# A change to a kernel

A Trainium2 kernel in raw Bass. Each change is traced through the code before it is run; then its result is given, and at the end why.

## The inputs

From the reference program:

~~~python
D_MODEL = 1024
BATCH = 1
SEQ = 512
DEPTH = 2
CHUNK = 64
N_META = 16
N_A_LAYERS = DEPTH // 2
N_B_LAYERS = DEPTH - N_A_LAYERS
S5_GROUP = 16
S5_GROUPS = D_MODEL // S5_GROUP
S5_STATE = 64
S5_MIN_STEP = 1e-3
S5_MAX_STEP = 1e-1
N_HEADS = 16
N_KV_HEADS = 4
HEAD_DIM = 64
GQ = N_HEADS // N_KV_HEADS
WINDOW = 128
WINDOW_CHUNKS = WINDOW // CHUNK
FFN_DIM = 2816
CONV_WIDTH = 3
RMS_EPS = 1e-6
NEG_INF = -1e30
kernel_name = 'yoco_s5_swa_sink_convffn_meta'
_drawn_inputs = setup_inputs
def setup_inputs(seed: int = 0) -> dict:
    key = jax.random.key(seed)
    ks = jax.random.split(key, 24)
    nrm = jax.random.normal
    f32 = jnp.float32
    D, F, G, P, Hc = D_MODEL, FFN_DIM, S5_GROUPS, S5_STATE, S5_GROUP
    qd, kvd = N_HEADS * HEAD_DIM, 2 * N_KV_HEADS * HEAD_DIM
    n_idx = jnp.arange(P, dtype=f32)
    return {
        'x': nrm(ks[0], (BATCH, SEQ, D), f32),
        'meta': nrm(ks[1], (N_META, D), f32),
        's5_norm': 1.0 + 0.02 * nrm(ks[2], (N_A_LAYERS, D), f32),
        's5_lambda_re': -0.5 + 0.01 * nrm(ks[3], (N_A_LAYERS, G, P), f32),
        's5_lambda_im': math.pi * n_idx + 0.01 * nrm(ks[4], (N_A_LAYERS, G, P), f32),
        's5_log_step': jax.random.uniform(ks[5], (N_A_LAYERS, G), f32, math.log(S5_MIN_STEP), math.log(S5_MAX_STEP)),
        's5_b_re': nrm(ks[6], (N_A_LAYERS, G, P, Hc), f32) * (2 * Hc) ** -0.5,
        's5_b_im': nrm(ks[7], (N_A_LAYERS, G, P, Hc), f32) * (2 * Hc) ** -0.5,
        's5_c_re': nrm(ks[8], (N_A_LAYERS, G, Hc, P), f32) * (2 * P) ** -0.5,
        's5_c_im': nrm(ks[9], (N_A_LAYERS, G, Hc, P), f32) * (2 * P) ** -0.5,
        's5_d': nrm(ks[10], (N_A_LAYERS, D), f32),
        's5_w_glu': nrm(ks[11], (N_A_LAYERS, D, 2 * D), f32) * D ** -0.5,
        'kv_norm': 1.0 + 0.02 * nrm(ks[12], (D,), f32),
        'w_kv': nrm(ks[13], (D, kvd), f32) * D ** -0.5,
        'attn_norm': 1.0 + 0.02 * nrm(ks[14], (N_B_LAYERS, D), f32),
        'w_q': nrm(ks[15], (N_B_LAYERS, D, qd), f32) * D ** -0.5,
        'sinks': 0.5 * nrm(ks[16], (N_B_LAYERS, N_HEADS), f32),
        'w_o': nrm(ks[17], (N_B_LAYERS, qd, D), f32) * qd ** -0.5,
        'ffn_norm': 1.0 + 0.02 * nrm(ks[18], (DEPTH, D), f32),
        'ffn_w_up': nrm(ks[19], (DEPTH, D, 2 * F), f32) * D ** -0.5,
        'ffn_conv': nrm(ks[20], (DEPTH, CONV_WIDTH, 2 * F), f32) * CONV_WIDTH ** -0.5,
        'ffn_w_down': nrm(ks[21], (DEPTH, F, D), f32) * F ** -0.5,
        'final_norm': 1.0 + 0.02 * nrm(ks[22], (D,), f32),
    }
def setup_inputs(seed=0):
    import zlib
    import numpy as np
    out = dict(_drawn_inputs(seed))
    spreads = {}
    factors = {'s5_norm': 5.671,
     's5_lambda_re': 8.0,
     's5_b_re': 2.898,
     's5_b_im': 2.92,
     's5_c_re': 2.888,
     's5_c_im': 2.876,
     'kv_norm': 8.0,
     'attn_norm': 8.0,
     'sinks': 4.288,
     'ffn_norm': 2.784,
     'final_norm': 2.825}
    for name, (base, spread) in spreads.items():
        noise = np.random.default_rng([zlib.crc32(name.encode()), seed]).standard_normal(out[name].shape)
        drawn = base * np.exp(spread * noise) if base else spread * noise
        out[name] = __import__('jax').numpy.asarray(drawn.astype(out[name].dtype))
    for name, factor in factors.items():
        out[name] = (out[name] * factor).astype(out[name].dtype)
    return out
~~~

## The kernel

This version passes the check below. Parts that the changes do not touch are left out, as marked.

~~~python
from contextlib import ExitStack
import numpy as np
import concourse.bass as bass
from concourse import mybir
F32 = mybir.dt.float32
F32R = mybir.dt.float32r
I32 = mybir.dt.int32
ACT = mybir.ActivationFunctionType
ALU = mybir.AluOpType
AX = mybir.AxisListType
P = 128
D = 1024
SEQ = 512
META = 16
L = SEQ + META
HALF = L // 2
KD = D // P
# ... lines 18 to 20 left out
G, S, HC = 64, 64, 16
T = 8
NC = L // T
# ... lines 24 to 27 left out
CH = 64
NCH = SEQ // CH
NQ = NCH + 1
BAND = 2 * CH
KEYS = BAND + META
HD = 64
HEADS = 16
KVH = 4
# ... lines 36 to 40 left out
S_GLU = 0
S_UP0 = S_GLU + 2 * KD
S_DN0 = S_UP0 + 2 * KF
S_KV = S_DN0 + 2 * KD
S_Q = S_KV + 4
# ... lines 46 to 50 left out
class Chain:
    def __init__(self, eng, sem):
        self.eng, self.sem, self.base, self.moving, self.k = eng, sem, 0, None, 0
    def did(self, ins):
        self.k += 1
        ins.then_inc(self.sem, 1)
# ... lines 57 to 60 left out
    def wait(self, value):
        self.eng.wait_ge(self.sem, value)
    def sync(self):
        self.eng.wait_ge(self.sem, self.value())
# ... lines 65 to 67 left out
    def loop(self, i, per):
        self.base, self.k = self.base + self.k - per, 0
        self.moving = self.eng.snap(i * per)
    def leave(self, n, per):
        assert self.k == per, (self.k, per)
        self.base, self.k, self.moving = self.base + per * (n + 1), 0, None
def trunk(nc, x, meta, s5_norm, s5_lambda_re, s5_lambda_im, s5_log_step, s5_b_re, s5_b_im, s5_c_re, s5_c_im,
          s5_d, s5_w_glu, kv_norm, w_kv, attn_norm, w_q, sinks, w_o, ffn_norm, ffn_w_up, ffn_conv, ffn_w_down,
          final_norm, out, k_scratch, v_scratch, dump=None, upto="end"):
    order = ["s5", "glu", "up0", "dn0", "attn", "up1", "dn1", "end"]
# ... lines 78 to 80 left out
    def at(name, col, cols, dtype=F32):
# ... lines 82 to 108 left out
    gain = lambda g: gains[:, g * KD:(g + 1) * KD]
    G_FFN = [0, 3]
# ... lines 111 to 119 left out
    xa_hi = tiles(za.put("xa_hi", KD * L, F32R), KD)
# ... lines 121 to 125 left out
    def tile_of(t, m, a=0, b=L):
        return t[:, m, a:b] if isinstance(m, int) else t[:, bass.ds(m, 1), a:b].rearrange("p a n -> p (a n)")
    def column(t, m):
        return t[:, m:m + 1] if isinstance(m, int) else t[:, bass.ds(m, 1)]
# ... lines 130 to 193 left out
    dist = zc.put("dist", NQ * KEYS)[:].rearrange("p (n j) -> p n j", n=NQ)
    vcur = zc.put("vcur", NCH * HD)[:].rearrange("p (n d) -> p n d", n=NCH)
    zc = Zone(Z_C + 3 * L + 2 * L, 2 * (L + 2) + 2 * L + L)
    mneg = tiles(zc.put("mneg", 2 * NQ), 2)
    den = tiles(zc.put("den", 2 * NQ), 2)
    esnk = tiles(zc.put("esnk", 2 * NQ), 2)
    rden = tiles(zc.put("rden", 2 * NQ), 2)
    dint = zc.put("dint", KEYS * NQ, I32)
# ... lines 202 to 206 left out
    kvt = tiles(zb.put("kvt", 4 * L), 4)
    vtok = zb.put("vtok", 5 * 2 * P)[:].rearrange("p (n c) -> p n c", n=5)
    za = Zone(Z_A, 2 * KD * L)
    qt = za.put("qt", 2 * NQ * P)[:].rearrange("p (e n x f) -> p e n x f", e=2, n=NQ, x=2)
    kcur = za.put("kcur", NQ * KEYS)[:].rearrange("p (n j) -> p n j", n=NQ)
    prob = za.put("prob", 2 * NQ * KEYS)[:].rearrange("p (b n j) -> p b n j", b=2, n=NQ)
    probm = za.put("probm", 2 * NQ * META)[:].rearrange("p (b n j) -> p b n j", b=2, n=NQ)
    pt = za.put("pt", NQ * P)[:].rearrange("p (n q) -> p n q", n=NQ)
# ... lines 215 to 225 left out
    with ctx:
        sem = lambda name: ctx.enter_context(nc.semaphore(name))
# ... lines 228 to 230 left out
        raw_landed = [sem("raw_landed0"), sem("raw_landed1")]
        hi_done, lo_done, slab_used = sem("hi_done"), sem("lo_done"), sem("slab_used")
        act_chain, dve_chain, pool_chain = sem("act_chain"), sem("dve_chain"), sem("pool_chain")
        consts_set, x_in, par_in, rows_in, b_in, c_in, g5_in, d_in, xt_in = (
            sem(n) for n in ("consts_set", "x_in", "par_in", "rows_in", "b_in", "c_in", "g5_in", "d_in", "xt_in"))
        angles_ready, sincos_ready, par_ready, ssq5_ready, rst5_ready, xn_ready = (
            sem(n) for n in ("angles_ready", "sincos_ready", "par_ready", "ssq5_ready", "rst5_ready", "xn_ready"))
        s5_full = sem("s5_full")
        s5_free = [sem(f"s5_free{n}") for n in range(4)]
        lpow_ready, cpow_ready, dskip_ready, toep_zero = (
            sem(n) for n in ("lpow_ready", "cpow_ready", "dskip_ready", "toep_zero"))
        win_t_ready, kern_d_ready = (sem(n) for n in ("win_t_ready", "kern_d_ready"))
        bpad_ready, zpad_zero, zpad_ready, zpad_used = (
            sem(n) for n in ("bpad_ready", "zpad_zero", "zpad_ready", "zpad_used"))
        toep_in = [sem(f"toep_in{b}") for b in range(4)]
        glu_x_hi = sem("glu_x_hi")
        glu_sig, glu_mul, ubuf_zero = sem("glu_sig"), sem("glu_mul"), sem("ubuf_zero")
        RES = ("glu", "dn0", "o", "dn1")
        h_done, sq_done, acc_zero, acc_done, x_hi_done, x_lo_done = (
            {p: sem(f"{n}_{p}") for p in RES} for n in ("h_done", "sq_done", "acc_zero", "acc_done", "x_hi_done",
                                                        "x_lo_done"))
        stat_full, stat_read, rinv_ready = (
            {p: sem(f"{n}_{p}") for p in ("glu", "dn0", "o")} for n in ("stat_full", "stat_read", "rinv_ready"))
        UPS = ("up0", "up1")
        up_evicted, tap_done, conv_gate, silu_done, act_done, act_hi_done, act_lo_done = (
# ... lines 256 to 263 stand in the diff
        pt_full, pt_copied, pv_done, ao_hi_done, ao_lo_done = (
            sem(n) for n in ("pt_full", "pt_copied", "pv_done", "ao_hi_done", "ao_lo_done"))
        hg_done, ot_full, ot_copied, fin_full, fin_rms, fin_rinv, scaled_act, scaled_dve, written = (
            sem(n) for n in ("hg_done", "ot_full", "ot_copied", "fin_full", "fin_rms", "fin_rinv", "scaled_act",
                             "scaled_dve", "written"))
        block = ctx.enter_context(nc.Block())
        fills = ["par", "c0", "c1"] + [f"u{b}" for b in range(8)]
        for b in range(8):
            fills += [f"w{b}", f"v{b}"] + [f"g{b // 2}"] * (b % 2 == 0)
            fills += [f"y{b - 2}"] * (b >= 2) + [f"t{b - 3}"] * (b >= 3)
        fills += ["y6", "t5", "y7", "t6", "h0", "h1", "h2", "h3", "t7", "h4", "h5", "h6", "h7"]
        fill_of = {name: n for n, name in enumerate(fills)}
        fslot = lambda name: slot[fill_of[name] % 4]
        N_FILLS = [len([n for n in range(len(fills)) if n % 4 == k]) for k in range(4)]
# ... lines 278 to 285 left out
        def _(sp):
            dma = sp.dma_start
            dma(pm["lr"][0:PAIRS, :], s5_lambda_re[0].rearrange("(q t) s -> q (t s)", t=2)).then_inc(par_in, 16)
            dma(pm["li"][0:PAIRS, :], s5_lambda_im[0].rearrange("(q t) s -> q (t s)", t=2)).then_inc(par_in, 16)
            dma(lst[0:PAIRS, :], s5_log_step[0].rearrange("(q t) -> q t", t=2)).then_inc(par_in, 16)
            dma(xc[0:2, :], meta.rearrange("(c t) d -> c (t d)", t=T)).then_inc(x_in, 16)
            dma(xc[2:NC, :], x[0].rearrange("(c t) d -> c (t d)", t=T)).then_inc(x_in, 16)
            for t in range(T):
                dma(g5row[0:G, t * HC:(t + 1) * HC], s5_norm[0].rearrange("(g h) -> g h", g=G)).then_inc(g5_in, 16)
            for n, g in enumerate((ffn_norm[0], kv_norm, attn_norm[0], ffn_norm[1], final_norm)):
                dma(grow[n * KD:(n + 1) * KD, :], g.rearrange("(k p) -> k p", p=P)).then_inc(rows_in, 16)
            dma(crow[0:4 * KF, :].rearrange("q (r p) -> q r p", r=3),
                ffn_conv.rearrange("l t (m p) -> (l t m) p", p=P).rearrange("(r q) p -> q r p", r=3)
                ).then_inc(rows_in, 16)
            dma(sinkrow[:, :], sinks[0].partition_broadcast(P)).then_inc(rows_in, 16)
            for r, b in enumerate((s5_b_re, s5_b_im)):
                dma(braw[r], b[0].rearrange("(q t) s h -> (t s) q h", t=2)).then_inc(b_in, 16)
            for r, c in enumerate((s5_c_re, s5_c_im)):
                for t in range(2):
                    dma(craw[r][:, :, t, :],
                        c[0].rearrange("g h s -> (g h) s").rearrange("(r q) s -> q r s", r=KD)).then_inc(c_in, 16)
            for g2 in range(2):
                dma(drow[g2 * HC:(g2 + 1) * HC], s5_d[0].rearrange("(q g h) -> g q h", g=2, h=HC)[g2].partition_broadcast(HC)
                    ).then_inc(d_in, 16)
            sp.wait_ge(toep_zero, 1)
            for b in range(4):
                sp.wait_ge(kern_d_ready, b + 1)
                for t in range(T):
                    for g2 in range(2):
                        dma(toep[t * HC:(t + 1) * HC, 16 * b:16 * (b + 1), t * HC:TH].rearrange(
                                "p (q g) c -> p q g c", g=2)[:, :, g2],
                            kern[g2 * HC:(g2 + 1) * HC, b % 2, :, 0:TH - t * HC]).then_inc(toep_in[b], 16)
            def load(buf, src, nk, split):
                if split is not None:
                    sp.wait_ge(hi_done, split)
                    sp.wait_ge(lo_done, split)
                dma(raw[:, buf, 0:nk * P].rearrange("p (k c) -> p k c", k=nk), src).then_inc(raw_landed[buf], 16)
            sp.wait_ge(win_t_ready, 8)
            load(0, glu_v[:, :, 0:P], KD, None)
            load(1, glu_v[:, :, D:D + P], KD, None)
            full_wait(sp, "y3")
            dma(xt[:, :].rearrange("p (n d) -> p n d", n=4), x[0].rearrange("(n p) d -> p n d", p=P)).then_inc(xt_in, 16)
            dma(xt_meta[0:META, :], meta).then_inc(xt_in, 16)
            load(0, glu_v[:, :, P:2 * P], KD, 1)
            load(1, glu_v[:, :, D + P:D + 2 * P], KD, 2)
            def two_streams(w, start, turns, other, base):
                with sp.Fori(start, turns) as i:
                    cols = [sp.snap(i * (2 * P) + c) for c in (0, other, P, other + P)]
                    split = [sp.snap(i * 4 + (base + n - 1)) for n in range(4)]
                    for n in range(4):
                        load(n % 2, w[:, :, bass.ds(cols[n], P)], KD, split[n])
            def down(w, base):
                with sp.Fori(0, KD) as i:
                    col = sp.snap(i * P)
                    split = [sp.snap(i * 2 + (base + n - 1)) for n in range(2)]
                    for n in range(2):
                        load(n, w[:, n * KS:(n + 1) * KS, bass.ds(col, P)], KS, split[n])
            def one_stream(w, tiles, base):
                with sp.Fori(0, tiles // 2) as i:
                    cols = [sp.snap(i * (2 * P) + n * P) for n in range(2)]
                    split = [sp.snap(i * 2 + (base + n - 1)) for n in range(2)]
                    for n in range(2):
                        load(n, w[:, :, bass.ds(cols[n], P)], KD, split[n])
            two_streams(glu_v, 1, KD // 2, D, S_GLU)
            if runs("up0"):
                two_streams(up_v[0], 0, KF // 2, FFN, S_UP0)
            if runs("dn0"):
                down(dn_v[0], S_DN0)
            if runs("attn"):
                one_stream(kv_v, 4, S_KV)
                for n in range(2):
# ... lines 357 to 369 stand in the diff
                    for half in range(2):
                        rows = slice(half * CH, (half + 1) * CH)
                        dma(kcur[rows, 1:NCH, 0:CH],
                            kj[:, META:L - CH].rearrange("d (n f) -> d n f", f=CH)).then_inc(k_in, 16)
                        dma(kcur[rows, 0:NCH, CH:BAND],
# ... lines 375 to 380 stand in the diff
                    dma(vcur[0:CH, 1:NCH, :], vj[META:L - CH, :].rearrange("(n f) d -> f n d", f=CH)).then_inc(v_in, 16)
# ... lines 382 to 388 stand in the diff
                    cols = [sp.snap(j * (2 * P) + n * P) for n in range(2)]
# ... lines 390 to 396 stand in the diff
            if runs("dn1"):
                down(dn_v[1], S_DN1)
                for n in range(4):
                    sp.wait_ge((scaled_act, scaled_dve)[n % 2], n // 2 + 1)
                    dma(out[0, n * P:(n + 1) * P, :], otok[:, n, :]).then_inc(written, 16)
                sp.wait_ge(written, 64)
            if dump is not None:
                ahead = {"glu": (up_v[0], KD), "up0": (dn_v[0], KS), "dn0": (kv_v, KD), "attn": (up_v[1], KD), "up1": (dn_v[1], KS)}
                if upto in ahead:
                    w, nk = ahead[upto]
                    load(0, w[:, 0:nk, 0:P], nk, {"glu": S_UP0, "up0": S_DN0, "dn0": S_KV, "attn": S_UP1, "up1": S_DN1}[upto] - 1)
                last = [p for p in RES if runs({"glu": "glu", "dn0": "dn0", "o": "attn", "dn1": "dn1"}[p])][-1]
                sp.wait_ge(h_done[last], KD)
                dma(dump, h).then_inc(written, 16)
                sp.wait_ge(written, 16 if upto != "end" and upto != "dn1" else 80)
        @block.scalar
        def _(act):
            chain = Chain(act, act_chain)
            run = nc.scalar.activation
            def split(s, buf, raw_count, nk):
                act.wait_ge(raw_landed[buf], raw_count)
                act.wait_ge(slab_used, s - 1)
                run(w_hi[:, buf, 0:nk * P], raw[:, buf, 0:nk * P], ACT.Copy).then_inc(hi_done, 1)
            def landed(buf, s):
                return 8 * (s - buf) + 16
            def split_at(base, m, per, q, nk):
                buf = (base + q) % 2
                split(m * per + (base + q), buf, m * (8 * per) + landed(buf, base + q), nk)
            act.wait_ge(angles_ready, 1)
            run(pm["s"][0:PAIRS, :], pm["a"][0:PAIRS, :], ACT.Sin)
            run(pm["c"][0:PAIRS, :], pm["b"][0:PAIRS, :], ACT.Sin).then_inc(sincos_ready, 1)
# ... lines 428 to 430 left out
            for t in range(T):
                if t >= 2:
                    chain.wait(chain.value() - 1)
                chain.did(run(junk[:, (t % 2) * D:(t % 2 + 1) * D], xc[0:NC, t * D:(t + 1) * D], ACT.Square,
                              accum_out=ssq5[0:NC, t:t + 1]))
            chain.sync()
            run(ssq5[0:NC, :], ssq5[0:NC, :], ACT.Sqrt, scale=1.0 / D, bias=eps[0:NC, :]).then_inc(ssq5_ready, 1)
            act.wait_ge(rst5_ready, 1)
            for t in range(T):
                run(xn[0:NC, :, t, :], xc[0:NC, t * D:(t + 1) * D].rearrange("c (g h) -> c g h", g=G), ACT.Copy,
                    scale=rst5[0:NC, t:t + 1]).then_inc(xn_ready, 1)
            for r in range(2):
                name = f"c{r}"
                full_wait(act, name)
                for t in range(2):
                    part = slice(t * S, (t + 1) * S)
                    ins = run(cpow[r][part, :, 0, :].rearrange("p (b x) h -> p b x h", b=2),
                              fslot(name)[part, :, :].rearrange("p b (x t h) -> p b x t h", t=2, h=HC)[:, :, :, t, :],
                              ACT.Copy, scale=(1.0, -1.0)[r])
                frees(ins, name)
            def input_map(b):
                name = f"w{b}"
                full_wait(act, name)
                frees(run(win[:, b % 2].rearrange("p r q s -> p r (q s)"), fslot(name)[:, :, :], ACT.Copy), name)
            def kernels(b):
# ... lines 456 to 459 left out
                frees(run(kern[0:2 * HC, b % 2].rearrange("p (a q) c -> p a (q c)", a=2), fslot(name)[0:2 * HC, :, :],
                          ACT.Copy), name)
            def gelu(k):
# ... lines 463 to 466 left out
                for half in range(2):
                    ins = run(gy[0:NC, k % 2].rearrange("c t (b g h) -> c b g t h", b=2, h=HC)[:, half],
                              fslot(name)[0:NC, half, :].rearrange("p (g t h) -> p g t h", g=4, t=T),
                              ACT.Gelu_apprx_tanh)
                frees(ins, name)
            def glu_operand(k):
                name = f"t{k}"
                full_wait(act, name)
                for half in range(2):
                    ins = run(xa_hi[:, k, :].rearrange("p (c b t) -> p b t c", b=2, t=T // 2)[:, half],
                              fslot(name)[:, half, 0:4 * NC].rearrange("p (t c) -> p t c", t=4), ACT.Copy)
                ins.then_inc(glu_x_hi, 1)
            def stream(k):
                name = f"h{k}"
                full_wait(act, name)
                run(h[:, k, 0:META + 2 * P], fslot(name)[:, 0, 0:META + 2 * P], ACT.Copy)
                frees(run(h[:, k, META + 2 * P:L], fslot(name)[:, 1, 0:2 * P], ACT.Copy), name)
# ... lines 484 to 498 left out
            run(w_hi[:, 0, 0:KD * P], raw[:, 0, 0:KD * P], ACT.Copy).then_inc(hi_done, 1)
# ... lines 500 to 504 left out
            def residual(p, m, par, g):
                act.wait_ge(h_done[p], m + 1)
                if not isinstance(m, int) or m >= 2:
                    act.wait_ge(acc_done[p], m - 1)
                run(sq[:, par, :], tile_of(h, m), ACT.Square).then_inc(sq_done[p], 1)
                if g is not None:
                    mi = m if isinstance(m, int) else act.snap(m)
                    run(tile_of(xa_hi, mi), tile_of(h, mi), ACT.Copy, scale=column(gain(g), mi)
                        ).then_inc(x_hi_done[p], 1)
            def rms(p):
                act.wait_ge(stat_full[p], 1)
                run(halves(rinv[:, :]), acc_of(3), ACT.Sqrt, scale=1.0 / D, bias=eps[:, :]).then_inc(stat_read[p], 1)
            def gate(m, par):
                act.wait_ge(slab_used, m * 2 + (S_GLU + 2))
                if not isinstance(m, int) or m >= 2:
                    act.wait_ge(h_done["glu"], m - 1)
                run(halves(sig[:, par, :]), acc_of(2 * par + 1), ACT.Sigmoid).then_inc(glu_sig, 1)
            def glu_tile(m, par, nxt=KD):
                if isinstance(m, int) and m == 0:
                    act.wait_ge(raw_landed[1], 16)
                    run(w_hi[:, 1, 0:KD * P], raw[:, 1, 0:KD * P], ACT.Copy).then_inc(hi_done, 1)
                else:
                    split_at(S_GLU, m, 2, 1, KD)
                    gate(m - 1, 1 - par)
                    residual("glu", m - 1, 1 - par, None)
                split_at(S_GLU, m, 2, 2, nxt)
            glu_tile(0, 0)
            glu_tile(1, 1)
            with act.Fori(1, KD // 2) as i:
# ... lines 534 to 540 stand in the diff
                    if not isinstance(m, int) or m >= 1:
                        act.wait_ge(act_done[p], m)
                    w = column(cw[:, l, 2, :], q * KF + m if isinstance(m, int) else act.snap(m + q * KF))
                    run(cbuf[:, q, :], ubuf[:, q, 2:L + 2], ACT.Copy, scale=w).then_inc(tap_done[p], 1)
                def gate_tile(m):
                    tap(0, m)
                    act.wait_ge(conv_gate[p], m + 1)
                    run(cbuf[:, 0, :], cbuf[:, 0, :], ACT.Silu).then_inc(silu_done[p], 1)
                def val_tile(m):
                    tap(1, m)
                    act.wait_ge(act_done[p], m + 1)
                    run(tile_of(act_hi, m), abuf[:, :], ACT.Copy).then_inc(act_hi_done[p], 1)
                def tile(m, n2):
                    split_at(base, m, 2, 1, KD)
                    if isinstance(m, int) and m == 0:
                        rms(before)
                    else:
                        val_tile(m - 1 if isinstance(m, int) else act.snap(m - 1))
                    split_at(base, m, 2, 2, n2)
                    gate_tile(m)
                tile(0, KD)
                tile(1, KD)
                with act.Fori(1, KF // 2 - 1) as i:
                    for e in range(2):
                        tile(act.snap(i * 2 + e), KD)
                tile(KF - 2, KD)
                tile(KF - 1, KS)
                val_tile(KF - 1)
            def down(p, base, g, nxt):
                def tile(m, par, n2):
# ... lines 571 to 577 stand in the diff
                    if n2:
                        split_at(base, m, 2, 2, n2)
                    if p == "dn1" and not (isinstance(m, int) and m == 0):
                        out_copy(m - 1 if isinstance(m, int) else act.snap(m - 1), 1 - par)
                tile(0, 0, KS)
                tile(1, 1, KS)
                with act.Fori(1, KD // 2 - 1) as i:
                    for e in range(2):
                        tile(act.snap(i * 2 + e), e, KS)
                tile(KD - 2, 0, KS)
                tile(KD - 1, 1, nxt)
                residual(p, KD - 1, 1, g)
                if p == "dn1":
                    out_copy(KD - 1, 1)
            def out_copy(m, par):
                act.wait_ge(ot_full, m + 1)
                o = otok[:, :, m * P:(m + 1) * P] if isinstance(m, int) else otok[:, :, bass.ds(act.snap(m * P), P)]
                run(o, slot[2 + par][:, 0, :].rearrange("p (n c) -> p n c", n=4), ACT.Copy).then_inc(ot_copied, 1)
            def attention():
                split_at(S_KV, 0, 2, 1, KD)
                rms("dn0")
                split_at(S_KV, 1, 2, 0, KD)
                for k in range(KD):
                    run(xq_hi[:, k, :], h[:, k, :], ACT.Copy, scale=gain(G_ATT)[:, k:k + 1]).then_inc(xq_hi_done, 1)
                split_at(S_KV, 1, 2, 1, KD)
                split_at(S_Q, 0, 2, 0, KD)
                act.wait_ge(v_full, 1)
                run(vtok[:, 0:4, :].rearrange("p n (a c) -> p a n c", a=2),
                    slot[2][:, :, :].rearrange("p a (n c) -> p a n c", n=4), ACT.Copy).then_inc(v_copied, 1)
                run(vtok[0:META, 4, :], slot[3][0:META, 0, 0:2 * P], ACT.Copy).then_inc(v_copied, 1)
                split_at(S_Q, 0, 2, 1, KD)
                def heads(j, hp, par, ahead):
                    for t in range(GRP):
                        three = slice(GRP * t, GRP * (t + 1))
                        act.wait_ge(m_ready, hp * GRP + (t + 1))
                        for n in range(GRP * t, GRP * (t + 1)):
                            if n == GRP * t + 1:
                                run(esnk[:, par, three], mneg[:, par, three], ACT.Exp, bias=column(sink, hp))
                            ins = run(prob[:, par, n, :], prob[:, par, n, :], ACT.Exp, bias=mneg[:, par, n:n + 1],
                                      accum_out=den[:, par, n:n + 1])
                        ins.then_inc(exp_done, 1)
                    if ahead:
                        split_at(S_Q, j, 2, 2 + par, KD)
                    act.wait_ge(pv_done, hp + 1)
                    run(tile_of(ao_hi, hp, META, L), slot[2][:, 1, :], ACT.Copy)
                    run(tile_of(ao_hi, hp, 0, META), slot[3][:, 0, 0:META], ACT.Copy).then_inc(ao_hi_done, 1)
# ... lines 624 to 627 left out
                        heads(j, act.snap(j * 2 + e), e, True)
                heads(KVH - 1, HP - 2, 0, True)
                heads(KVH - 1, HP - 1, 1, False)
                def o_tile(m, par):
                    if isinstance(m, int):
                        split(S_O + m + 1, 1 - par, landed(1 - par, S_O + m + 1), KD)
                    else:
                        split(m + (S_O + 1), 1 - par, m * 8 + landed(1 - par, S_O + 1), KD)
                    if not (isinstance(m, int) and m == 0):
                        residual("o", m - 1 if isinstance(m, int) else act.snap(m - 1), 1 - par, G_FFN[1])
                o_tile(0, 0)
                o_tile(1, 1)
                with act.Fori(1, KD // 2) as i:
                    for e in range(2):
# ... lines 642 to 651 stand in the diff
            if runs("attn"):
                attention()
            if runs("up1"):
                up("up1", 1, S_UP1, "o", KS)
            if runs("dn1"):
                down("dn1", S_DN1, None, 0)
                act.wait_ge(fin_full, 1)
                run(rinv[:, 0:4], slot[3][:, 1, 0:4], ACT.Sqrt, scale=1.0 / D, bias=eps[:, :]).then_inc(fin_rms, 1)
                act.wait_ge(fin_rinv, 1)
                for n in (0, 2):
                    run(otok[:, n, :], otok[:, n, :], ACT.Copy, scale=rinv[:, n:n + 1]).then_inc(scaled_act, 1)
        @block.tensor
        def _(pe):
# ... lines 665 to 752 left out
            def stream(k):
                ps = begin(f"h{k}")
                tr(ps[:, 0, 0:META], xt_meta[0:META, k * P:(k + 1) * P], ident[0:META, 0:META])
                for n in range(4):
                    col = (META, META + P, 0, P)[n]
# ... lines 758 to 782 left out
            def slab(s, buf, dst, x_hi, x_lo, k0=0, nk=KD, opens=True, closes=True, ready=None, cut=HALF):
                pe.wait_ge(hi_done, s + 1)
                pe.wait_ge(lo_done, s + 1)
                for k in range(nk):
                    if ready is not None:
                        ready(k)
                    for n, (w, xx) in enumerate(((w_hi, x_hi), (w_hi, x_lo), (w_lo, x_hi))):
                        for half, (a, b) in enumerate(((0, cut), (cut, L))):
                            ins = mm(slot[dst][:, half, 0:b - a], w[:, buf, k * P:(k + 1) * P], xx[:, k0 + k, a:b],
                                     start=opens and k == 0 and n == 0, stop=closes and k == nk - 1 and n == 2)
                ins.then_inc(slab_used, 1)
            def operand_ready(p):
                def ready(k):
                    pe.wait_ge(x_hi_done[p], k + 1)
                    pe.wait_ge(x_lo_done[p], k + 1)
                return ready
            def statistics(p):
                pe.wait_ge(acc_done[p], KD)
                for half in range(2):
                    ins = mm(slot[3][:, half, 0:HALF], ones[:, :], acc[:, half * HALF:(half + 1) * HALF],
                             start=True, stop=True)
                ins.then_inc(stat_full[p], 1)
# ... lines 805 to 807 left out
            def glu_pair(m, e):
                for q in range(2):
                    if isinstance(m, int) and m < 2:
                        pe.wait_ge(s5_free[2 * e + q], N_FILLS[2 * e + q])
                    elif q == 0:
                        pe.wait_ge(glu_mul, m - 1)
                    slab(m * 2 + (S_GLU + q), q, 2 * e + q, xa_hi, xa_lo,
                         ready=glu_ready if isinstance(m, int) and m == 0 and q == 0 else None)
# ... lines 816 to 820 left out
            def up(p, base, before, slots_free):
                for q in range(4):
# ... lines 823 to 825 left out
                    slab(base + q, q % 2, q, xa_hi, xa_lo, ready=operand_ready(before) if q == 0 else None)
# ... lines 827 to 829 left out
                with pe.Fori(1, KF // 2) as i:
                    for q in range(4):
                        pe.wait_ge(up_evicted[p], i * 4 + (q - 3))
                        slab(i * 4 + (base + q), q % 2, q, xa_hi, xa_lo)
            def down(p, base, before, hook=None):
                def tile(m, e):
                    if isinstance(m, int) and m < 2:
# ... lines 837 to 839 left out
                    if isinstance(m, int) and m == 0:
                        pe.wait_ge(act_hi_done[before], KF - 1)
                        pe.wait_ge(act_lo_done[before], KF - 1)
                    slab(m * 2 + base, 0, e, act_hi, act_lo, 0, KS, True, False)
# ... lines 844 to 854 left out
            def attention():
                for q in range(4):
                    if q < 2:
                        pe.wait_ge(h_done["dn0"], KD - 1 + q)
                    if q == 3:
                        pe.wait_ge(stat_read["dn0"], 1)
# ... lines 861 to 863 left out
                def q_slab(hp, e, first=False):
# ... lines 865 to 867 left out
                    if first:
                        pe.wait_ge(kv_evicted, 1)
# ... lines 870 to 873 left out
                pe.wait_ge(kv_evicted, 4)
# ... lines 875 to 879 left out
                ins.then_inc(v_full, 1)
                pe.wait_ge(v_copied, 2)
                bank = [slot[1][:, 0, :], slot[1][:, 1, :], slot[2][:, 0, :]]
                o_real, o_meta = slot[2][:, 1, :], slot[3][:, 0, :]
                def heads(j, hp, e, ahead):
# ... lines 885 to 899 left out
                    def product(t):
                        pe.wait_ge(pt_copied, hp * GRP + (t + 1))
                        for n in range(GRP):
                            blk = GRP * t + n
                            for half in range(2):
                                part = slice(half * HD, (half + 1) * HD)
# ... lines 906 to 915 left out
                    pe.wait_ge(v_in, j * 80 + 80)
# ... lines 917 to 919 left out
                    if ahead:
                        pe.wait_ge(q_evicted, hp + 2)
                        if e == 1:
                            pe.wait_ge(k_in, j * 96 + 192)
                    product(2).then_inc(pv_done, 1)
                pe.wait_ge(q_evicted, 1)
                pe.wait_ge(k_in, 96)
# ... lines 927 to 948 left out
            if runs("up0"):
                up("up0", S_UP0, "glu", lambda q: pe.wait_ge(glu_mul, KD - 1 + q // 2))
# ... lines 951 to 956 left out
            if runs("dn1"):
# ... lines 958 to 975 left out
                pe.wait_ge(acc_done["dn1"], KD)
# ... lines 977 to 981 left out
        def _(dve):
# ... lines 983 to 1066 left out
            for half in range(2):
                part = slice(half * CH, (half + 1) * CH)
# ... lines 1069 to 1082 left out
            for r in range(2):
                for g2 in range(2):
                    part = slice(g2 * S, (g2 + 1) * S)
# ... lines 1086 to 1161 left out
            def states(b):
# ... lines 1163 to 1166 left out
                for u in (2 * b, 2 * b + 1):
# ... lines 1168 to 1173 left out
                    for g2 in range(2):
                        part = slice(g2 * S, (g2 + 1) * S)
# ... lines 1176 to 1211 left out
            def update(p, m, e, g, last_slab):
                dve.wait_ge(slab_used, last_slab)
                hm = halves(tile_of(h, m))
                tt(hm, acc_of(e), hm, ALU.add).then_inc(h_done[p], 1)
                if g is not None:
                    dve.wait_ge(x_hi_done[p], m + 1)
# ... lines 1218 to 1233 left out
            def glu(m, e):
# ... lines 1235 to 1237 left out
                tt(tile_of(h, m), tile_of(h, m), sig[:, e, :], ALU.add).then_inc(h_done["glu"], 1)
# ... lines 1239 to 1241 left out
            def up(p, l, before):
                inverse_rms(before)
                per = 3
                def tile(m):
# ... lines 1246 to 1248 left out
                    for q in range(2):
                        dve.wait_ge(slab_used, m * 2 + ((S_UP0, S_UP1)[l] + q + 1))
# ... lines 1251 to 1277 left out
            def attention():
                inverse_rms("dn0", scaled=True)
                dve.wait_ge(rinv_ready["dn0"], 2)
                for q in range(4):
                    dve.wait_ge(slab_used, S_KV + q + 1)
                    tt(halves(kvt[:, q, :]), acc_of(q), halves(rinv[:, :]), ALU.mult).then_inc(kv_evicted, 1)
# ... lines 1284 to 1289 left out
                def q_out(hp, e):
                    dve.wait_ge(slab_used, hp + (S_Q + 1))
                    if not isinstance(hp, int) or hp >= 2:
                        dve.wait_ge(scores_done, (hp - 1) * GRP)
                    for x in range(2):
                        part = slice(x * HD, (x + 1) * HD)
                        real = slot[0][part].rearrange("p a n -> p (a n)")[:, META:META + 2 * (512 - META)].rearrange(
                            "p (a n) -> p a n", a=2)[:, :, 0:SEQ // 2]
                        tt(qt[part, e, 0:NCH, x, :].rearrange("p (a n) f -> p a n f", a=2),
                           real.rearrange("p a (n f) -> p a n f", f=CH),
                           rinv8[part, META:L].rearrange("p (a n f) -> p a n f", a=2, f=CH), ALU.mult)
                        ins = tt(qt[part, e, NCH, x, 0:META], slot[0][part, 0, 0:META], rinv8[part, 0:META], ALU.mult)
                    ins.then_inc(q_evicted, 1)
                def heads(hp, e, ahead):
                    def scores(t):
                        three = slice(GRP * t, GRP * (t + 1))
                        dve.wait_ge(scores_done, hp * GRP + (t + 1))
                        s = prob[:, e, three, :]
                        link(stt(s, dist[:, three, :], column(negslope, hp),
                                 bank[t][:, 0:GRP * KEYS].rearrange("p (n j) -> p n j", n=GRP), ALU.mult, ALU.add))
# ... lines 1310 to 1312 left out
                    def denominators(t):
                        three = slice(GRP * t, GRP * (t + 1))
# ... lines 1315 to 1323 left out
                    if ahead:
                        q_out(hp + 1 if isinstance(hp, int) else dve.snap(hp + 1), 1 - e)
                    for t in range(GRP):
                        three = slice(GRP * t, GRP * (t + 1))
                        dve.wait_ge(pt_full, hp * GRP + (t + 1))
                        if t == 0 and (not isinstance(hp, int) or hp >= 1):
                            dve.wait_ge(pv_done, hp)
                        copy(pt[:, three, :], bank[t][:, 0:GRP * P].rearrange("p (n q) -> p n q", n=GRP))
                        copy(ptm[0:GRP * META, t, :], bank[t][0:GRP * META, GRP * P:(GRP + 1) * P]
                             ).then_inc(pt_copied, 1)
                    dve.wait_ge(ao_hi_done, hp + 1)
                    tt(tile_of(ao_lo, hp, META, L), slot[2][:, 1, :], f32(tile_of(ao_hi, hp, META, L)), ALU.subtract)
                    tt(tile_of(ao_lo, hp, 0, META), slot[3][:, 0, 0:META], f32(tile_of(ao_hi, hp, 0, META)), ALU.subtract
                       ).then_inc(ao_lo_done, 1)
                dve.wait_ge(pads_zero, 1)
# ... lines 1339 to 1349 left out
                loop_2(KD, lambda m, e: update("o", m, e, G_FFN[1], m + (S_O + 1)))
            if runs("up0"):
                for k in range(KD):
                    dve.wait_ge(x_hi_done["glu"], k + 1)
                    stt(xa_lo[:, k, :], h[:, k, :], gain(G_FFN[0])[:, k:k + 1], f32(xa_hi[:, k, :]),
                        ALU.mult, ALU.subtract).then_inc(x_lo_done["glu"], 1)
                up("up0", 0, "glu")
            if runs("dn0"):
                loop_2(KD, lambda m, e: update("dn0", m, e, G_KV, m * 2 + (S_DN0 + 2)))
# ... lines 1359 to 1362 left out
            if runs("dn1"):
                def out_update(m, e):
                    update("dn1", m, e, None, m * 2 + (S_DN1 + 2))
                    dve.wait_ge(h_done["dn1"], m + 1)
                    if not isinstance(m, int) or m >= 2:
                        dve.wait_ge(ot_full, m - 1)
                    ts(sig[:, e, :], tile_of(h, m), column(gain(G_FIN), m), None, ALU.mult).then_inc(hg_done, 1)
# ... lines 1370 to 1377 left out
        def _(pool):
# ... lines 1379 to 1382 left out
            nc.gpsimd.affine_select(out=ident[:, :], in_=ident[:, :], compare_op=ALU.not_equal, fill=1.0, base=0,
                                    pattern=[[-1, P]], channel_multiplier=1)
# ... lines 1385 to 1394 left out
            def output_maps(b):
                q4 = slice(4 * b, 4 * b + 4)
# ... lines 1397 to 1446 left out
            def add_square(p, m, par):
                pool.wait_ge(sq_done[p], m + 1)
                if isinstance(m, int) and m == 0:
                    pool.wait_ge(acc_zero[p], 1)
                else:
                    pool.wait_ge(acc_done[p], m)
                tt(acc[:, :], acc[:, :], sq[:, par, :], ALU.add).then_inc(acc_done[p], 1)
# ... lines 1454 to 1462 left out
            less = lambda m: m - 1 if isinstance(m, int) else pool.snap(m - 1)
            is0 = lambda m: isinstance(m, int) and m == 0
            low(0, 0, KD)
            def glu(m, e, last):
                low(m * 2 + (S_GLU + 1), 1, KD)
                if is0(m):
# ... lines 1469 to 1471 left out
                    memset(acc[:, :], 0.0).then_inc(acc_zero["glu"], 1)
                    memset(vcur[0:CH, 0, :], 0.0)
                    memset(ubuf[:, :, 0:2], 0.0).then_inc(ubuf_zero, 1)
                else:
                    add_square("glu", less(m), 1 - e)
                low(m * 2 + (S_GLU + 2), 0, KD)
            loop_2(KD, glu)
            add_square("glu", KD - 1, 1)
            def up(p, base, before):
                def act_low(m):
                    pool.wait_ge(act_hi_done[p], m + 1)
                    tt(tile_of(act_lo, m), abuf[:, :], f32(tile_of(act_hi, m)), ALU.subtract).then_inc(act_lo_done[p], 1)
                def tile(m, e, last):
                    low(m * 2 + (base + 1), 1, KD)
                    if not is0(m):
                        act_low(less(m))
# ... lines 1488 to 1515 stand in the diff
                add_square(p, KD - 1, 1)
            def attention():
                low(S_KV + 1, 1, KD)
                low(S_KV + 2, 0, KD)
                pool.wait_ge(dist_abs, 1)
                memset(dist[:, 0, 0:CH], FAR)
                memset(dist[:, NCH, 0:BAND], FAR).then_inc(dist_set, 1)
                low(S_KV + 3, 1, KD)
                low(S_Q, 0, KD)
                pool.wait_ge(slab_used, S_Q)
                memset(kcur[:, 0, 0:CH], 0.0)
                memset(kcur[:, NCH, 0:BAND], 0.0)
                memset(qt, 0.0)
                memset(ptm, 0.0)
                memset(vmet, 0.0).then_inc(pads_zero, 1)
                low(S_Q + 1, 1, KD)
                def heads(j, hp, e, ahead):
                    for t in range(GRP):
                        three = slice(GRP * t, GRP * (t + 1))
                        pool.wait_ge(rden_ready, hp * GRP + (t + 1))
                        s = prob[:, e, three, :]
                        tt(s[:, :, 0:BAND], s[:, :, 0:BAND], rden[:, e, three, None].to_broadcast([P, GRP, BAND]), ALU.mult)
                        tt(probm[:, e, three, :], s[:, :, BAND:KEYS], rden[:, e, three, None].to_broadcast([P, GRP, META]),
                           ALU.mult).then_inc(p_ready, 1)
                    if ahead:
                        low(hp + (S_Q + 2), e, KD)
# ... lines 1542 to 1548 left out
                pool.wait_ge(stat_full["dn0"], 1)
# ... lines 1550 to 1558 left out
            if runs("up0"):
                up("up0", S_UP0, "glu")
            if runs("dn0"):
                down("dn0", S_DN0, KD)
# ... lines 1563 to 1571 left out
def kernel(**inputs):
# ... lines 1573 to 1581 left out
    k_scratch = nc.dram_tensor("k_scratch", (KVH, HD, L), F32, kind="Internal").ap()
    v_scratch = nc.dram_tensor("v_scratch", (L, KVH * HD), F32, kind="Internal").ap()
    trunk(nc, *args, out, k_scratch, v_scratch)
    r = run_bass_kernel_spmd(nc, [arrays], core_ids=[0])
    return r.results[0]["out"]
~~~

## The check

Each version is built for the chip and then run in the instruction-level simulator with its race detector on. The run must end, and the outputs must be finite and agree with the reference within bounds. A version can fail by a data race, a semaphore race, a deadlock, NaN or inf, wrong values, a read of memory that it has not written, or a refusal by the build. The simulator fills memory that was never written with NaN and refuses most reads of bytes that still belong to an earlier tile.

## Change 1, to the kernel above

~~~diff
--- before.py
+++ after.py
@@ -256,8 +256,8 @@
             {p: sem(f"{n}_{p}") for p in UPS} for n in ("up_evicted", "tap_done", "conv_gate", "silu_done", "act_done",
                                                         "act_hi_done", "act_lo_done"))
         dint_set, dist_abs, dist_set, pads_zero = (sem(n) for n in ("dint_set", "dist_abs", "dist_set", "pads_zero"))
-        kv_evicted, v_full, v_copied, kv_written, k_in, v_in = (
-            sem(n) for n in ("kv_evicted", "v_full", "v_copied", "kv_written", "k_in", "v_in"))
+        kv_evicted, v_full, v_copied, k_written, v_written, k_in, v_in = (
+            sem(n) for n in ("kv_evicted", "v_full", "v_copied", "k_written", "v_written", "k_in", "v_in"))
         xq_hi_done, xq_lo_done, q_evicted, scores_done, m_ready, exp_done, rden_ready, p_ready = (
             sem(n) for n in ("xq_hi_done", "xq_lo_done", "q_evicted", "scores_done", "m_ready", "exp_done",
                              "rden_ready", "p_ready"))
@@ -357,13 +357,8 @@
                     load(n, q_v[:, :, n * P:(n + 1) * P], KD, S_Q + n - 1)
                 for a in range(2):
                     sp.wait_ge(kv_evicted, a + 1)
-                    dma(k_scratch[2 * a:2 * a + 2].rearrange("t d n -> (t d) n"), kvt[:, a, :]).then_inc(kv_written, 16)
-                sp.wait_ge(v_copied, 2)
-                dma(v_scratch[META:L, :].rearrange("(n p) c -> p n c", p=P), vtok[:, 0:4, :]).then_inc(kv_written, 16)
-                dma(v_scratch[0:META, :], vtok[0:META, 4, :]).then_inc(kv_written, 16)
-                sp.wait_ge(kv_written, 64)
-                sp.wait_ge(pads_zero, 1)
-                def kv_load(j, j64, scored, used):
+                    dma(k_scratch[2 * a:2 * a + 2].rearrange("t d n -> (t d) n"), kvt[:, a, :]).then_inc(k_written, 16)
+                def k_load(j, scored):
                     kj = k_scratch[bass.ds(j, 1)].rearrange("a d n -> (a d) n") if not isinstance(j, int) else k_scratch[j]
                     if scored is not None:
                         sp.wait_ge(scores_done, scored)
@@ -375,6 +370,7 @@
                             kj[:, META:L].rearrange("d (n f) -> d n f", f=CH)).then_inc(k_in, 16)
                         dma(kcur[rows, :, BAND:KEYS],
                             kj[:, None, 0:META].to_broadcast([HD, NQ, META])).then_inc(k_in, 16)
+                def v_load(j64, used):
                     if used is not None:
                         sp.wait_ge(pv_done, used)
                     vj = v_scratch[:, bass.ds(j64, HD)]
@@ -382,7 +378,15 @@
                     dma(vcur[CH:P, 0:NCH, :], vj[META:L, :].rearrange("(n f) d -> f n d", f=CH)).then_inc(v_in, 16)
                     for n in range(GRP):
                         dma(vmet[n * META:(n + 1) * META, n, :], vj[0:META, :]).then_inc(v_in, 16)
-                kv_load(0, 0, None, None)
+                sp.wait_ge(k_written, 32)
+                sp.wait_ge(slab_used, S_Q)
+                k_load(0, None)
+                sp.wait_ge(v_copied, 2)
+                dma(v_scratch[META:L, :].rearrange("(n p) c -> p n c", p=P), vtok[:, 0:4, :]).then_inc(v_written, 16)
+                dma(v_scratch[0:META, :], vtok[0:META, 4, :]).then_inc(v_written, 16)
+                sp.wait_ge(v_written, 32)
+                sp.wait_ge(pads_zero, 1)
+                v_load(0, None)
                 with sp.Fori(1, KVH) as j:
                     j64, scored, used = sp.snap(j * HD), sp.snap(j * (2 * GRP)), sp.snap(j * 2)
                     jr = sp.snap(j * 1)
@@ -390,7 +394,8 @@
                     split = [sp.snap(j * 2 + (S_Q + n - 1)) for n in range(2)]
                     for n in range(2):
                         load(n, q_v[:, :, bass.ds(cols[n], P)], KD, split[n])
-                    kv_load(jr, j64, scored, used)
+                    k_load(jr, scored)
+                    v_load(j64, used)
                 one_stream(o_v, KD, S_O)
             if runs("up1"):
                 two_streams(up_v[1], 0, KF // 2, FFN, S_UP1)
@@ -534,7 +539,12 @@
                 for e in range(2):
                     glu_tile(act.snap(i * 2 + e), e)
             gate(KD - 1, 1)
-            residual("glu", KD - 1, 1, None)
+            act.wait_ge(slab_used, S_UP0)
+            for k in range(KD):
+                if k == KD - 1:
+                    residual("glu", k, 1, None)
+                run(xa_hi[:, k, :], h[:, k, :], ACT.Copy, scale=gain(G_FFN[0])[:, k:k + 1]
+                    ).then_inc(x_hi_done["glu"], 1)
             def up(p, l, base, before, nxt):
                 def tap(q, m):
                     act.wait_ge(up_evicted[p], m * 2 + (q + 1))
@@ -571,7 +581,7 @@
                     split_at(base, m, 2, 1, KS)
                     if not (isinstance(m, int) and m == 0):
                         residual(p, m - 1 if isinstance(m, int) else act.snap(m - 1), 1 - par, g)
-                    elif p == "dn0":
+                    if p == "dn0" and isinstance(m, int) and m == KD - 2:
                         act.wait_ge(dint_set, 2)
                         run(dist[:, :, :], dint[:, :].rearrange("p (n j) -> p n j", n=NQ), ACT.Abs
                             ).then_inc(dist_abs, 1)
@@ -642,10 +652,6 @@
                         o_tile(act.snap(i * 2 + e), e)
                 residual("o", KD - 1, 1, G_FFN[1])
             if runs("up0"):
-                act.wait_ge(slab_used, S_UP0)
-                for k in range(KD):
-                    run(xa_hi[:, k, :], h[:, k, :], ACT.Copy, scale=gain(G_FFN[0])[:, k:k + 1]
-                        ).then_inc(x_hi_done["glu"], 1)
                 up("up0", 0, S_UP0, "glu", KS)
             if runs("dn0"):
                 down("dn0", S_DN0, G_KV, KD)
@@ -1488,28 +1494,28 @@
                     low(m * 2 + (base + 2), 0, KS if last else KD)
                 loop_2(KF, tile)
                 act_low(KF - 1)
+            def distances(half):
+                pool.wait_ge(stat_full["glu"], 1)
+                if half:
+                    pool.wait_ge(acc_done["dn0"], 1)
+                d = dint[:, :].rearrange("p (n j) -> p n j", n=NQ)
+                part, io = slice(half * CH, (half + 1) * CH), nc.gpsimd.iota
+                io(d[part, 0:NCH, 0:BAND], pattern=[[0, NCH], [-1, BAND]], base=CH, channel_multiplier=1)
+                io(d[part, 0:NCH, BAND:KEYS], pattern=[[CH, NCH], [-1, META]], base=META, channel_multiplier=1)
+                io(d[part, NCH, 0:BAND], pattern=[[-1, BAND]], base=0, channel_multiplier=1)
+                io(d[part, NCH, BAND:KEYS], pattern=[[-1, META]], base=0, channel_multiplier=1).then_inc(dint_set, 1)
+                pool.wait_ge(dint_set, half + 1)
             def down(p, base, nxt):
                 def tile(m, e, last):
                     if is0(m):
                         pool.wait_ge(act_done[{"dn0": "up0", "dn1": "up1"}[p]], KF)
-                        if p == "dn0":
-                            pool.wait_ge(stat_full["glu"], 1)
-                            d = dint[:, :].rearrange("p (n j) -> p n j", n=NQ)
-                            for half in range(2):
-                                part = slice(half * CH, (half + 1) * CH)
-                                io = nc.gpsimd.iota
-                                io(d[part, 0:NCH, 0:BAND], pattern=[[0, NCH], [-1, BAND]], base=CH, channel_multiplier=1)
-                                io(d[part, 0:NCH, BAND:KEYS], pattern=[[CH, NCH], [-1, META]], base=META,
-                                   channel_multiplier=1)
-                                io(d[part, NCH, 0:BAND], pattern=[[-1, BAND]], base=0, channel_multiplier=1)
-                                io(d[part, NCH, BAND:KEYS], pattern=[[-1, META]], base=0, channel_multiplier=1
-                                   ).then_inc(dint_set, 1)
-                                pool.wait_ge(dint_set, half + 1)
                         pool.wait_ge(stat_full[{"dn0": "glu", "dn1": "o"}[p]], 1)
                         memset(acc[:, :], 0.0).then_inc(acc_zero[p], 1)
                     low(m * 2 + (base + 1), 1, KS)
                     if not is0(m):
                         add_square(p, less(m), 1 - e)
+                    if p == "dn0" and isinstance(m, int) and m < 2:
+                        distances(m)
                     if not last or nxt:
                         low(m * 2 + (base + 2), 0, nxt if last else KS)
                 loop_2(KD, tile)
~~~

### Trace

1. The diff, hunk by hunk.
 - Semaphores: `kv_written` becomes `k_written` and `v_written`.
 - SP, attention set-up: the K stores count on `k_written`. `kv_load` splits into `k_load(j, scored)` (writes `kcur`, counts `k_in`) and `v_load(j64, used)` (writes `vcur`, `vmet`, counts `v_in`). `k_load(0, None)` now runs before the V stores and before `pads_zero`, behind a new `sp.wait_ge(slab_used, S_Q)`.
 - SP loop: `k_load(jr, scored)` then `v_load(j64, used)`.
 - ACT, end of glu: the eight `xa_hi` copies move up, with `residual("glu", 7, ...)` just before the last.
 - ACT `down`: the Abs from `dint` to `dist` moves from tile 0 to tile 6.
 - ACT, `runs("up0")`: the old copies and their wait are removed.
 - Pool `down`: the iotas move to `distances(half)`, called in tiles 0 and 1; the memset of `acc` now precedes them.

2. Semaphore counts. K: two DMAs of 16, so `sp.wait_ge(k_written, 32)` is the full count. V: `vtok[:, 0:4, :]` and `vtok[0:META, 4, :]`, again 32. No smaller threshold is waited on, so a mixture of partial increments cannot satisfy either. One extra semaphore stays within the 256 on the core, of which some are reserved: the printed list is roughly half that. No printed line still uses `kv_written`.

3. DRAM order. `k_load(0)` reads `k_scratch[0]` after both K stores have landed. `v_load(0)` reads `v_scratch` after `v_written` 32. The Trainium skill (DMA page) says that a DMA reading another DMA's output must wait for its completion semaphore; both do. The sources are covered: `kv_evicted` a+1 for `kvt[:, a]`, and `v_copied` 2 for `vtok`.

4. Does the early `k_load(0)` overwrite live bytes? `kcur` lies in `Z_A`, at columns 2304 to 3600 after `qt`, where `xa_hi` (8*528 = 4224 columns) was. The last readers are the four KV slabs, S_KV to S_KV+3 = S_Q-1. Each increments `slab_used` once on its last matmul, so `slab_used >= S_Q` means that those reads are over. DVE's reads of `xa_hi` for the low parts come before `x_lo_done`, for which `operand_ready` has the PE wait before the slabs. The Q operand `xq_hi` must stay live while `kcur` is used for all heads, and Pool already writes `kcur` after the same threshold. The region is free.

5. Can the loads race with Pool's pads, now that SP no longer waits on `pads_zero` first? Pool writes `kcur[:, 0, 0:CH]` and `kcur[:, NCH, 0:BAND]`. The DMAs write blocks 1..7 in 0:64, blocks 0..7 in 64:128, and all nine blocks in 128:144. Block 0: pad 0:64, load 64:144. Block 8: pad 0:128, load 128:144. No byte is shared. `memset(qt, 0.0)` ends at column 2304, where `kcur` starts.

6. Who now tells the PE that the pads are zero? Formerly `k_in` implied it; now it does not. The PE waits `pe.wait_ge(q_evicted, 1)` and `pe.wait_ge(k_in, 96)` before the first scores. The `q_evicted` increment is in `q_out`, and DVE's printed `dve.wait_ge(pads_zero, 1)` follows the definitions of `q_out` and `heads`; the calls of them are in left-out lines after it. As DVE's queue is FIFO, the first `q_evicted` follows `pads_zero`, which is the increment on the last of the memsets. Pool cores take their instructions in order, so that completion covers each core's earlier pads. The chain holds.

7. `v_load(0)` writes `vmet` and `vcur`. Pool's `memset(vmet, 0.0)` does overlap the meta loads, but `sp.wait_ge(pads_zero, 1)` stays in front. `vcur[0:CH, 0, :]` was zeroed back in glu and is not loaded over (1:NCH for that half).

8. Trips of the SP loop. `k_in`: 3 DMAs x 2 halves = 96 per group. `v_in`: 2 + 3 = 80 per group. j=1: `scored` = 6, `used` = 2; j=2: 12 and 4; j=3: 18 and 6. The PE's `j * 96 + 192` and `j * 80 + 80` still match. K for j=1 waits for six score groups, which needed `k_in` 96, so increments of two groups do not mix.

9. Can SP stall at `slab_used >= S_Q`? The loads for slabs up to S_Q+1 have been issued above. KV slabs need splits by ACT and Pool, neither of which waits there on the V stores or `k_in`. Pool reaches `pads_zero` after `low(S_Q)`, and ACT reaches `v_copied` after `split_at(S_Q, 0, 2, 0, KD)`; both slabs are loaded. No cycle.

10. Glu copies. For m=1..7, `glu_tile(m)` runs `residual("glu", m - 1, ...)`, so by the end ACT has waited `h_done["glu"]` >= 7: `h[:, 0..6]` is final. At k=7 `residual` first waits for 8, and its `sq[:, 1]` write waits `acc_done` >= 6. Overwriting `xa_hi` needs glu slabs 0..15 finished: S_UP0 = 16, and `gate(7, 1)` already waits 14 + 2 = 16. DVE's last update touches tile 7 only. Increments of `x_hi_done["glu"]` remain eight, because the residuals pass `None`.

11. Could that hoist form a cycle? Copies 0..6 wait on nothing more than step 10 gives. DVE's tile 7 needs `glu_sig`, issued by the gate before them. DVE's `xa_lo` loop and the PE's `operand_ready` consume afterwards. `gain(G_FFN[0])` is prepared in left-out lines. ACT has already observed seven DVE updates, but the gain writer itself cannot be confirmed from the printed code.

12. Pool tile 0: `act_done["up0"]` 22 is still waited before anything, so `dint` (overlaying the `ubuf`/`cbuf` zone) is free. `acc` is zeroed after `stat_full["glu"]`, then `low(base + 1)`, then `distances(0)`; `dint_set` = 1. Tile 1: `add_square(p, 0, 0)` raises `acc_done["dn0"]` to 1, then `distances(1)` waits for 1, already assured by its own queue; `dint_set` = 2. Is m=1 an int in Pool's `loop_2`? That line is left out. Tile 0 must be static, and the parity argument and ACT's peeling of tiles 0 and 1 suggest pairs; a dynamic m=1 would starve `dint_set` 2.

13. ACT at m=6: `tile(KD - 2, 0, KS)` is a static call, so the Abs is emitted once. It waits `dint_set` 2, set in Pool tile 1, which needs only `sq_done` 1 from ACT's tile 1. No cycle. The Abs reads all 128 partitions: halves 0:64 and 64:128, all four block and key rectangles. `dist` is now written later than before, but before Pool's `dist_abs` wait in attention, so first readers keep their order. `dint` lives until tile 6; its zone mates `mneg`, `den`, `esnk`, `rden` are disjoint.

14. Forecast. Nothing found fails. The riskiest new access is the early `k_load(0)` into `kcur`. `sp.wait_ge(slab_used, S_Q)` closes it against the KV slabs, and disjoint rectangles plus `q_evicted` close it against the pads. Residual doubt is Pool's unseen `loop_2` (a hang if tile 1 is not static). The version is expected to pass.

Verdict before the run: it passes the check (chance of passing: 89 in 100).

### Result

The version passed the check.

## Why change 1 passed

A near version failed with a data race:

~~~text
RaceCondition: Serialization hazard (Pool instruction with Q7 core 4 writing SBUF partitions 64-79 then Pool instruction with Q7 core 0 writing SBUF partitions 64-79): the earlier instruction is Pool instruction #174 and engine Pool is only synchronized with Pool instructions through #171 when the current instruction issues; two Q7 cores both reading, or both writing, the same 16 SBUF partitions at the same time can corrupt data and hang the Pool engine (seen on trn2 hardware). Make the Pool engine wait for the earlier instruction's completion before it issues the current one.
Earlier instruction:
[cut]
~~~

From that version to this one:

~~~diff
--- before.py
+++ after.py
@@ -1497,4 +1497,6 @@
             def distances(half):
                 pool.wait_ge(stat_full["glu"], 1)
+                if half:
+                    pool.wait_ge(acc_done["dn0"], 1)
                 d = dint[:, :].rearrange("p (n j) -> p n j", n=NQ)
                 part, io = slice(half * CH, (half + 1) * CH), nc.gpsimd.iota
~~~

The easiest place to break was `distances(1)` in Pool's tile 1. Its iotas write `slice(half * CH, (half + 1) * CH)`, partitions 64 to 127. Counted from that start partition, core 0 writes 64-79. The operation just before, the `tt` on `acc[:, :]` in `add_square`, starts at partition 0, so its core 4 writes 64-79; the body of `low(...)`, which comes before it, is left out. Pool's queue does not hold core 0 back until core 4 is done (the Trainium skill's GPSIMD page).

`pool.wait_ge(acc_done["dn0"], 1)` keeps it right: that increment is on the add, whose completion needs all eight cores, and so covers earlier Pool work.

The near version lacks exactly this wait. Its message names core 4, then core 0, on 64-79, with Pool synchronized through #171 and #174 outstanding. The part shown does not name the source lines; likely #174 is that add and the later one the first iota of half 1. The rule comes from the message.

Half 0 starts at partition 0, so its cores match the map of its printed neighbour, the memset of `acc[:, :]`. `pool.wait_ge(dint_set, half + 1)` closes each half. Before the change, the first half's `dint_set` wait stood directly before the second half; the move put other Pool work between them.

On a chip. No chip run of this version is shown, and a pass in the simulator leaves that open.

The trace in hindsight. The forecast was right, but step 12 passed over the deciding line. Its words "already assured by its own queue" are false: add_square's increment comes at completion, and Pool's queue does not order core 4's write before core 0's, so the wait is needed. Step 13's "which needs only `sq_done` 1" is false: the printed lines also wait for `acc_zero["dn0"]` 1, `stat_full["glu"]` 1 and `acc_done["dn0"]` 1, besides `low`'s left-out waits. Step 14 named `k_load(0)` the riskiest access; the core change at partition 64 was not considered.

The numbers of steps 4 to 10 hold on recount: `kcur` columns 2304 to 3600, 96 and 80 per load group, 16 for S_UP0. Steps 4, 6, 11 and 12 rested partly on left-out lines (the KV slab calls, the `q_out` calls, gain writer, `loop_2`, the `dint` overlay); the pass settles those for the simulator.

To carry over. When Pool work on a partition slice that does not start at 0 is moved behind full-width Pool work, check for a wait on the earlier instruction's completion, since the cores are counted from each operand's start partition.
